# A change to a kernel

A Trainium2 kernel in Tile. Each change is traced through the code before it is run; then its result is given, and at the end why.

## The inputs

From the reference program:

~~~python
D_MODEL = 1024
BATCH = 1
SEQ = 256
DEPTH = 2
GRID_W = 64
CTX_LEN = 256
HEAD_DIM = 64
A_HEADS = (D_MODEL // HEAD_DIM) // 2
A_KV_HEADS = 2
A_WIDTH = A_HEADS * HEAD_DIM
B_HEADS = (D_MODEL // HEAD_DIM) // 2
B_WIDTH = B_HEADS * HEAD_DIM
DECAY_LORA = 64
ICLR_LORA = 64
GATE_LORA = 128
C_HEADS = D_MODEL // HEAD_DIM
C_KV_HEADS = 4
C_WIDTH = C_HEADS * HEAD_DIM
WINDOW = 128
Q_BLOCK = 128
D_FF = 2816
N_MOD = 9
ROPE_THETA = 10000.0
EPS = 1e-6
GN_EPS = 64e-5
NEG_BIG = -1e30
A_COLS = A_WIDTH + 2 * A_KV_HEADS * HEAD_DIM
A_SPLITS = (A_WIDTH, A_WIDTH + A_KV_HEADS * HEAD_DIM)
RWKV_COLS = 3 * B_WIDTH + 2 * DECAY_LORA + 2 * ICLR_LORA + GATE_LORA
RWKV_SPLITS = (B_WIDTH, 2 * B_WIDTH, 3 * B_WIDTH, 3 * B_WIDTH + 2 * DECAY_LORA,
               3 * B_WIDTH + 2 * DECAY_LORA + 2 * ICLR_LORA)
EVEN_COLS = A_COLS + RWKV_COLS
ODD_COLS = C_WIDTH + 2 * C_KV_HEADS * HEAD_DIM
ODD_SPLITS = (C_WIDTH, C_WIDTH + C_KV_HEADS * HEAD_DIM)
ATTN_QBLOCK = 128
def setup_inputs(seed=0):
    out = dict(first_inputs(seed))
    for name, value in second_inputs(seed + 1).items():
        if name != "x":
            out[name + "_2"] = value
    return out
def setup_inputs(seed=0):
    import zlib
    import numpy as np
    out = dict(_drawn_inputs(seed))
    spreads = {}
    factors = {'q_gain': 8.0,
     'k_gain': 8.0,
     'rwkv_w2': 4.206,
     'rwkv_k_k': 6.811,
     'rwkv_k_a': 4.948,
     'rwkv_gn_w': 8.0,
     'rwkv_gn_b': 8.0,
     'sink': 8.0,
     'l0_norm_2': 5.519,
     'l0_b_mod_2': 3.897,
     'l0_mla_q_norm_2': 8.0,
     'l0_mla_w_uq_2': 4.408,
     'l0_mla_kv_norm_2': 8.0,
     'l0_mlstm_conv_b_2': 64.0,
     'l0_mlstm_b_i_2': 63.922,
     'l0_mlstm_norm_2': 6.803,
     'l1_norm_2': 3.949,
     'l1_b_mod_2': 4.035,
     'l1_gla_norm_2': 8.0,
     'l1_na_rpb_2': 8.0}
    for name, (base, spread) in spreads.items():
        noise = np.random.default_rng([zlib.crc32(name.encode()), seed]).standard_normal(out[name].shape)
        drawn = base * np.exp(spread * noise) if base else spread * noise
        out[name] = __import__('jax').numpy.asarray(drawn.astype(out[name].dtype))
    for name, factor in factors.items():
        out[name] = (out[name] * factor).astype(out[name].dtype)
    return out
~~~

## The kernel

This version passes the check below. Parts that the changes do not touch are left out, as marked.

~~~python
from contextlib import ExitStack
import numpy as np
import concourse.bass as bass
import concourse.tile as tile
from concourse import mybir
F32 = mybir.dt.float32
F32R = mybir.dt.float32r
AF = mybir.ActivationFunctionType
ALU = mybir.AluOpType
AX = mybir.AxisListType
PSUM = bass.MemoryType.PSUM
D = 1024
# ... lines 13 to 16 left out
LAT = slice(0, 256)
CTX = slice(256, 512)
BOTH = slice(0, 512)
def weave(*gens):
    gens = [g if isinstance(g, tuple) else (g, 1) for g in gens]
    while gens:
        for g in list(gens):
            for _ in range(g[1]):
                try:
                    next(g[0])
                except StopIteration:
                    gens.remove(g)
                    break
# ... lines 30 to 34 left out
class Net:
# ... lines 36 to 43 left out
        self.hp = p("h", 1)
# ... lines 45 to 48 left out
    def setup(self):
        nc = self.nc
        self.par = {}
        small, at = self.load(self.const, "small"), 0
# ... lines 53 to 63 left out
        self.one = self.const.tile([128, 1], F32, name="one")
        nc.gpsimd.memset(self.one, 1.0)
        self.ident = self.par["ident"]
# ... lines 67 to 74 left out
        for k, src in (("a", "c_a"), ("b", "c_b")):
# ... lines 76 to 83 left out
        self.par[name] = t
# ... lines 85 to 98 left out
    def wload(self, w, r0, kt, c0, n):
        nc = self.nc
        _, raw = self.wraw(w[r0:r0 + kt * 128, c0:c0 + n].rearrange("(k p) n -> p k n", p=128), kt, n)
# ... lines 102 to 111 left out
    def proj(self, h, w, c0, ncols, n, done, r0=0, kt=KD, tok=slice(0, 512)):
        hi, lo = h
        step = 1024 // kt // 128 * 128
        for b in range(0, ncols, step):
            nb = min(step, ncols - b)
# ... lines 117 to 128 left out
        for s, _ in segs:
# ... lines 130 to 134 left out
    def proj_t(self, h, w, c0, ncols, toks, done, kt=KD):
# ... lines 136 to 138 left out
        for k0 in range(0, kt, step):
            wh, wl = self.wload(w, k0 * 128, step, c0, ncols)
            for t in toks:
                if k0 == 0:
                    q[t] = self.psa.tile([128, 512], F32, tag="a", name="ps_pt")
                sl = slice(t * 128, t * 128 + 128)
# ... lines 145 to 148 left out
    def mod_steps(self, name, w, fixes, gain=None):
# ... lines 150 to 152 left out
        for g in range((nch_all + 3) // 4):
# ... lines 154 to 191 left out
            sl = slice(g * 16, g * 16 + 4 * nch)
# ... lines 193 to 212 left out
        for _ in range(n):
# ... lines 214 to 223 left out
    def rstd(self, src, ngroups, ones, ntok, eps, dst, psp=None, scale=1.0):
# ... lines 225 to 230 left out
        nc.scalar.activation(dst, v, AF.Sqrt, bias=eps, scale=scale)
# ... lines 232 to 234 left out
    def stats(self, X, seg, bank=None):
        nc, pool = self.nc, self.normp
        bank = bank or (lambda name: self.psn.tile([128, 512], F32, tag="n", name=name))
# ... lines 238 to 252 left out
    def ahead(self, seg, bank=None):
# ... lines 254 to 289 left out
    def second(self, mod):
# ... lines 291 to 319 left out
        rs = [p.tile([128, 256], F32, tag=f"nacc{z}", name="nrs") for z in range(2)]
# ... lines 321 to 323 left out
        nc.vector.tensor_tensor(gg, g, self.M["s0"][:, 0, 8:16], ALU.mult)
# ... lines 325 to 329 left out
    def residual(self, ps, m, name, j, segs, X=None):
        X = self.X if X is None else X
# ... lines 332 to 334 left out
    def ffn(self, l, f, name, j, segs, ticks, before=lambda: None, tail=lambda: None):
# ... lines 336 to 338 left out
        with ExitStack() as es:
# ... lines 340 to 359 left out
            for half, pairs in enumerate((range(0, 6), range(6, 11))):
# ... lines 361 to 377 left out
                rest = 4 if two and half else 0
                wide = 8 // (nk - 8)
                side = {}
                def blocks(m):
                    r = pairs[0] * 256
                    if m % wide == 0:
                        side[0] = self.wload(w_out, r + 1024, nk - 8, m * 128, wide * 128)
                    c = slice(m % wide * 128, m % wide * 128 + 128)
# ... lines 386 to 391 left out
                for m in range(8 - rest):
                    b = blocks(m)
                    product(*b, slice(0, n))
# ... lines 395 to 406 left out
    def even_mixer(self, segs, ring):
        nc, tc = self.nc, self.tc
        w = self.i["even_w_in"]
        with ExitStack() as es:
# ... lines 411 to 416 left out
            for name in ("em_par", "em_lora", "em_mask"):
# ... lines 418 to 422 left out
            rt = T("rt", [128, 4, 512])
            qt = [T(f"q{m}", [128, 512]) for m in range(4)]
            lg = T("lg", [128, 512])
            c0 = T("c0", [128, 15])
            nc.vector.tensor_tensor(c0, mu[:, 0], mu[:, 1], ALU.add)
# ... lines 428 to 434 stand in the diff
            lora = [T(f"lora{j}", [128, 512]) for j in range(2)] + [lg]
            ka, kb = T("ka", [128, 512]), T("kb", [128, 512])
            va = T("va", [128, 4, 128])
            def shift(j, ps, out):
                v = lambda t: t.rearrange("p (s t) -> p s t", s=2)
# ... lines 440 to 442 left out
            with e2:
                pp = e2.enter_context(tc.tile_pool(name="emp", bufs=1))
# ... lines 445 to 451 left out
                def done_k(m, ps):
# ... lines 453 to 455 left out
                    self.rstd(sq, 2, self.par["head"], 512, self.eps[:, 0:1], kkr[:, m])
                def done_qk(dst, gain):
                    def f(m, ps):
                        d = dst[m]
                        sq = pp.tile([128, 512], F32, tag="t", name="qsq", bufs=2)
                        nc.scalar.activation(sq, ps, AF.Square)
                        r = pp.tile([128, 4, 2], F32, tag="qr", name="qr", bufs=2)
                        self.rstd(sq, 2, self.par["head64"], 512, self.eps[:, 0:1], r)
                        raw = pp.tile([128, 512], F32, tag="t2", name="qraw", bufs=2)
                        nc.scalar.activation(raw, ps, AF.Copy, scale=gain)
                        rb = self.psx.tile([128, 512], F32, tag="x", name="ps_qr")
                        self.bcast_heads(pp, rb, r)
                        nc.vector.tensor_tensor(d, raw, rb, ALU.mult)
                        self.rope1(d[:, :256], LAT)
                    return f
                def done_v(m, ps):
                    raw = pp.tile([128, 512], F32, tag="t2", name="vraw", bufs=2)
                    nc.scalar.copy(raw, ps)
                    tr = self.psx.tile([128, 512], F32, tag="x", name="ps_vt")
                    for t in range(4):
                        nc.tensor.transpose(tr[:, t * 128:(t + 1) * 128], raw[:, t * 128:(t + 1) * 128], self.ident)
                    nc.vector.tensor_copy(va.rearrange("p t f -> p (t f)"), tr)
# ... lines 478 to 483 left out
                self.proj(h, w, 768, 512, 512, lambda m, ps: shift(m, ps, rt[:, m]))
                self.proj(h, w, 1792, 512, 512, lambda m, ps: shift(8 + m, ps, vt[:, m]))
# ... lines 486 to 488 left out
            def out(e3, pb):
                parts = []
                def place(k):
                    if k % 4 == 0:
                        parts.append([pool.tile([128, 4, 512], F32R, tag=tag, name=f"o{n}", bufs=b)
                                      for n, pool, tag, b in (("h", front, "kt" if k else "vt", 1), ("l", pb, "AR", 2))])
# ... lines 495 to 504 left out
    def attend(self, p, pss, pst, pso, heads, q0s, n, q, k, v, scale, out, pre=None, sink=None, ahead=2, reverse=False, ring=True):
# ... lines 506 to 508 left out
        E, PT = {}, {}
        def scores(u):
# ... lines 511 to 524 left out
            if sink is not None:
# ... lines 526 to 529 left out
            E[u] = e
        def turn(u, i):
            m, par, b = u
            e = E.pop(u)
# ... lines 534 to 536 left out
            tr = pst.tile([128, 512], F32, tag="t", name="ps_ptr")
            for j in range(nk):
                nc.tensor.transpose(tr[:, j * 128:(j + 1) * 128], e[:, j * 128:(j + 1) * 128], self.ident)
            src = tr[:, :n].rearrange("p (k q) -> p k q", k=nk)
            src = src[:, :, ::-1] if reverse else src
            nc.scalar.copy(PT[m, par][:, :nk, b * 128:(b + 1) * 128], src)
        def values(m):
            o = pso.tile([128, 512], F32, tag="o", name="ps_o")
            for j in range(nk):
                for par in range(2):
                    nc.tensor.matmul(o[64 * par:64 * par + 64, :nq], v(2 * m + par, j), PT[m, par][:, j, :nq],
                                     start=j == 0, stop=j == nk - 1, tile_position=(0, 64 * par))
            out(m, o[:, :nq])
        per = 2 * len(q0s)
# ... lines 551 to 563 left out
    def global_attention(self, p, pss, pst, pso, qt, ka, kb, va):
        nc = self.nc
        rows = lambda h: slice(64 * (h % 2), 64 * (h % 2) + 64)
        for st, n0, nk in ((0, 0, 4), (1, 256, 2)):
            yield from self.attend(
                p, pss, pst, pso, range(4), (st * 256, st * 256 + 128), nk * 128,
# ... lines 570 to 572 left out
                lambda m, o: nc.vector.tensor_copy(qt[m][:, st * 256:st * 256 + 256], o), ring=False)
    def rwkv(self, es, er, front, rt, kt, vt, lora, kkr, E, attention, out):
        nc, tc = self.nc, self.tc
        pr, lw, mk = self.par["em_par"], self.par["em_lora"], self.par["em_mask"]
        w0 = pr[:, 32:40].rearrange("p (d m) -> p d m", d=2)
        a0 = pr[:, 40:48].rearrange("p (d m) -> p d m", d=2)
        k_k, k_a, r_k, gn_w, gn_b = (pr[:, 48 + 4 * z:52 + 4 * z] for z in range(5))
        w2, a2, g2 = lw[:, 0], lw[:, 1], lw[:, 2]
        mgm = mk[:, 0:128].rearrange("p (d t) -> p d t", d=2)
        lev = mk[:, 128:320].rearrange("p (l d t) -> p l d t", l=3, d=2)
        eye = mk[:, 320:352]
# ... lines 584 to 594 stand in the diff
            half0 = pf.tile([128, 16], F32, name="half0")
            half = pf.tile([128, 1], F32, name="half")
            nc.gpsimd.memset(half, 0.5)
            nc.vector.tensor_scalar(half0, pr[:, 32:48], 0.5, None, ALU.mult)
            ka1 = pf.tile([128, 8], F32, name="ka1")
# ... lines 600 to 603 left out
            nc.gpsimd.memset(c3(reset)[:, :, 0:1], 0.0)
            nc.gpsimd.memset(EC[:, :, :, 0:1], 1.0)
            for m in range(4):
# ... lines 607 to 611 left out
                nc.vector.scalar_tensor_tensor(rk, rt[:, m], r_k[:, m:m + 1], kt[:, m], ALU.mult, ALU.mult)
                yield
                for d in range(2):
                    step = 1 - 2 * d
                    rows = slice(64 * d, 64 * d + 64)
                    z = [psf.tile([128, 512], F32, tag="f", name="ps_z") for _ in range(2)]
                    nc.tensor.matmul(z[0], w2[rows, m * 128:m * 128 + 128], lora[0][rows], start=True, stop=True)
                    nc.tensor.matmul(z[1], a2[rows, m * 128:m * 128 + 128], lora[1][rows], start=True, stop=True)
                    sg, th, cs, E, Ei = (F(n) for n in ("sg", "th", "cs", "E", "Ei"))
                    j = d * 4 + m
                    nc.scalar.activation(sg, z[0], AF.Tanh, scale=0.5, bias=half0[:, j:j + 1])
                    nc.scalar.activation(th, z[1], AF.Tanh, scale=0.5, bias=half0[:, 8 + j:9 + j])
                    nc.scalar.activation(sg, sg, AF.Identity, scale=0.5, bias=half[:, 0:1])
                    nc.vector.tensor_tensor_scan(cs[:, ::step], reset, sg[:, ::step], 0.0, ALU.mult, ALU.add)
                    nc.scalar.activation(E, cs, AF.Exp, scale=-kap)
# ... lines 627 to 633 stand in the diff
                        nc.gpsimd.tensor_copy(EC[:, d, m, 8:9], e3[:, 15:16, 31])
                        nc.gpsimd.tensor_copy(EC[:, d, m, 9:16], e3[:, 0:7, 31])
                    else:
                        a_, b_, first = slice(0, 31), slice(1, 32), 31
# ... lines 638 to 661 stand in the diff
            weave(attention(e2), features(pf, psf))
        er.close()
        p = es.enter_context(tc.tile_pool(name="rwb", bufs=1))
        psp = es.enter_context(tc.tile_pool(name="psp", bufs=1, space=PSUM))
        psw = ew.enter_context(tc.tile_pool(name="psw", bufs=1, space=PSUM))
# ... lines 667 to 824 stand in the diff
            like = lambda t, v: t.rearrange("p m (a t) -> p m a t", a=v.shape[2])
            banks = list(banks)
            def Q(name):
                banks.append(banks.pop(0))
                return P(banks[-1], name)
            rv, kv = sel(rt), sel(kt)
            gv = sel(lora[2].unsqueeze(1))[:, 0]
            yc = Q("ps_yc")
# ... lines 833 to 838 left out
            self.rstd(flat(sq), 2, self.par["head64"], 512, self.eps[:, 1:2], r, Q)
            yield
            rb = Q("ps_yr")
            self.bcast_heads(p, rb, r, "ysq")
            nc.vector.tensor_tensor(flat(ycs), flat(ycs), rb, ALU.mult)
            b = Q("ps_g2")
# ... lines 845 to 851 left out
                    nc.vector.tensor_scalar(ycs[:, m], ycs[:, m], gn_w[:, m:m + 1], gn_b[:, m:m + 1], ALU.mult, ALU.add)
            nc.vector.tensor_tensor(like(ycs, rv), like(ycs, rv), kv, ALU.add)
            nc.vector.tensor_tensor(rv, like(ycs, rv), like(b.rearrange("p (m t) -> p m t", m=4), rv), ALU.mult)
            yield
# ... lines 856 to 862 stand in the diff
            if J in (4, 5):
                g.append(readout(span(128 * J - 256), "t"))
            weave(*g)
            U = Un
        ew.close()
        self.spare = lambda name: P("t", name)
        g = out(es, p)
        weave(chain(7, U), readout(span(64), "t"), until(g, "late"))
        weave(readout(ends, ("t", "c", "s0", "s1")))
        weave(g)
# ... lines 873 to 882 left out
    def odd_mixer(self, segs):
        nc, tc = self.nc, self.tc
        w = self.i["odd_w_in"]
        with ExitStack() as es:
# ... lines 887 to 902 left out
            with e2:
                pp = e2.enter_context(tc.tile_pool(name="omp", bufs=1))
                h = self.modulated(mod, segs)
                def done_k(m, ps):
                    nc.scalar.copy(ka[m], ps[:, :384])
                    self.rope1(ka[m][:, :128], slice(128, 256))
                    nc.vector.tensor_copy(kb[m][64:128], ka[m][0:64])
                    nc.vector.tensor_copy(kb[m][0:64], ka[m][64:128])
                def done_q(m, ps):
                    nc.scalar.copy(qt[m], ps[:, :256])
# ... lines 913 to 915 left out
                self.proj(h, w, 1024, 256, 384, done_k, tok=slice(128, 512))
                self.proj_t(h, w, 1280, 256, range(1, 4), lambda t, ps: nc.scalar.copy(va[:, t - 1], ps[:, :256]))
# ... lines 918 to 928 left out
    def mla_mlstm(self, segs):
        nc, tc = self.nc, self.tc
        w = self.i["l0_w_in_2"]
        with ExitStack() as es:
            front = p = es.enter_context(tc.tile_pool(name="s0", bufs=1))
# ... lines 934 to 945 left out
            R = lambda tag, n: p.tile([128, n, 512], F32R, tag=tag, name="l" + tag)
# ... lines 947 to 950 left out
            with ExitStack() as e2:
                pp = e2.enter_context(tc.tile_pool(name="s0p", bufs=1))
                self.psum(e2, 5, 1, 0, 2)
                h, finish = self.second(mod)
                S = lambda tag, shape, bufs=1: pp.tile(shape, F32, tag=tag, name=tag, bufs=bufs)
# ... lines 956 to 1072 left out
    def mlstm_gates(self, S, ps, tmp, bias, gt, gT, em, off):
# ... lines 1074 to 1090 left out
        half = (slice(0, 32), slice(32, 64))
        for d in range(2):
            st = 1 - 2 * d
# ... lines 1094 to 1098 left out
        for j in range(4):
            m2 = S("gm_", [64, 1], 2)
            for d in range(2):
                o = self.ORDER[d][j]
                st = 1 - 2 * d
# ... lines 1104 to 1128 left out
        for st, n0, nk in ((1, 256, 2), (0, 0, 4)):
# ... lines 1130 to 1135 left out
    def mlstm(self, es, front, Gl, gT, em, off, mqk, mv, mo, z, gain):
        nc, tc = self.nc, self.tc
        p = es.enter_context(tc.tile_pool(name="ml", bufs=1))
        pss = es.enter_context(tc.tile_pool(name="mls", bufs=2, space=PSUM))
        psg = es.enter_context(tc.tile_pool(name="mlg", bufs=1, space=PSUM))
        psh = es.enter_context(tc.tile_pool(name="mlh", bufs=1, space=PSUM))
        self.spare = lambda name: pss.tile([128, 512], F32, tag="s", name=name)
        T = lambda name, shape, bufs=1: p.tile(shape, F32, tag=name, name=name, bufs=bufs)
        tri = self.par["l0_mask"].rearrange("p (d t) -> p d t", d=2)
# ... lines 1145 to 1147 left out
        for h in range(4):
            W = []
            for d in range(2):
                r, o = 32 * d + h, self.ORDER[d]
                G = psg.tile([128, 512], F32, tag="g", name="ps_gl")
# ... lines 1153 to 1207 left out
    def gla_na(self, segs):
        nc, tc = self.nc, self.tc
        w = self.i["l1_w_in_2"]
        with ExitStack() as es:
            front = p = es.enter_context(tc.tile_pool(name="s1", bufs=1))
# ... lines 1213 to 1227 left out
            nb = T("nb", [128, 8, 6, 64])
            with ExitStack() as e2:
                pp = e2.enter_context(tc.tile_pool(name="s1p", bufs=1))
# ... lines 1231 to 1233 left out
                def twice(dst, n, scale):
                    def done(m, ps):
                        for par in range(2):
                            d = dst[2 * m + par]
                            rw = slice(64 * par, 64 * par + 64)
# ... lines 1239 to 1271 left out
                for i in range(2):
                    for hd in range(8):
                        src = bass.AP(tensor=rpb.tensor, offset=rpb.offset + hd * 465 + (4 + i) * 31 - 48, ap=[[1, 64], [31, 6], [1, 64]])
# ... lines 1275 to 1298 left out
    def gla(self, es, front, gq, gk, ls, gv, z, gain):
        nc, tc = self.nc, self.tc
        p = es.enter_context(tc.tile_pool(name="gl", bufs=1))
        psg = es.enter_context(tc.tile_pool(name="glg", bufs=3, space=PSUM))
        pso = es.enter_context(tc.tile_pool(name="glo", bufs=1, space=PSUM))
        T = lambda name, shape, bufs=1: p.tile(shape, F32, tag=name, name=name, bufs=bufs)
        half = (slice(0, 64), slice(64, 128))
        tau = 1 / 16
        one = T("one", [128, 256])
# ... lines 1308 to 1313 left out
        mask = self.par["l1_mask"].rearrange("p (l t) -> p l t", t=128)
        big = self.hp.tile([128, 32, 256], F32, tag="h", name="QK")
        Q, K = ([big[:, 8 * i + l] for l in range(7)] for i in range(2))
# ... lines 1317 to 1320 left out
        for h in range(4):
            b, bs = T("b", [128, 256]), T("bs", [128, 256])
            B = T("B", [128, 2])
            for d in range(2):
                st = 1 - 2 * d
# ... lines 1326 to 1349 left out
            E = T("E", [128, 2, 256])
# ... lines 1351 to 1358 left out
            ks = T("ks", [128, 2, 128])
# ... lines 1360 to 1386 left out
            A = T("A", [128, 2, 256], 2)
            for l in range(-1, 7):
# ... lines 1389 to 1394 left out
                dst = A.rearrange("p k (u t) -> p (k u) t", t=128)[:, 0::3]
# ... lines 1396 to 1424 left out
    def out_proj(self, name, src, w, mod, j, segs):
        nc, tc = self.nc, self.tc
        n = sum(s.stop - s.start for s, _ in segs)
        with ExitStack() as e2:
            pp = e2.enter_context(tc.tile_pool(name=name, bufs=1))
# ... lines 1430 to 1435 left out
    def out_halves(self, es, src, place, early, w, mod, j, segs, tail=lambda: None):
# ... lines 1437 to 1440 left out
        def prepare(ks):
            for k in ks:
                hi[k], lo[k] = place(k)
                self.split(hi[k], lo[k], src[k], "a" if k % 2 else "v", "v")
        def part(ks, ms, first):
            for m2 in ms[::2]:
                wh, wl = self.wload(w, ks[0] * 128, 4, m2 * 128, 256)
                for m in (m2, m2 + 1):
                    if first:
                        q[m] = self.psa.tile([128, 512], F32, tag="a", name="ps_pr")
                    sl = slice(128 * (m - m2), 128 * (m - m2) + 128)
# ... lines 1452 to 1466 left out
        if end == 6:
            ks = list(early) + late
# ... lines 1469 to 1471 left out
            for s, i in segs:
                for m in (6, 7):
                    sl = slice(128 * (m - 6), 128 * (m - 6) + 128)
# ... lines 1475 to 1481 left out
    def run(self, upto=99, frm=0):
# ... lines 1483 to 1486 left out
        m0 = self.mod_steps("0", self.i["w_mod"][0], fx)
# ... lines 1488 to 1494 left out
                      self.mod_steps("s0", self.i["l0_w_mod_2"], fs, "l0_norm"), self.mod_steps("s1", self.i["l1_w_mod_2"], fs, "l1_norm")]
# ... lines 1496 to 1536 left out
        dst = self.X[:, :, LAT]
        if upto == 9:
            self.final(self.par["gains"][:, 8:16], lambda k, t: nc.scalar.copy(self.X[:, k, LAT], t))
# ... lines 1540 to 1552 left out
PARAMS = {"c_a": (8, 2), "c_b": (8, 2), "b0": (72,), "b1": (72,), "bs0": (24,), "bs1": (24,), "sel": (16,), "ident": (128,), "mean1024": (1,), "head": (2,),
          "head64": (2,), "block": (128,), "centre": (128,), "swap": (128,), "gains": (16,), "l0_norm": (8,), "l1_norm": (8,)}
def layout(I):
    A = {}
    f = lambda a: np.ascontiguousarray(np.asarray(a))
    col = lambda a: np.asarray(a).reshape(-1, 128).T
    A["x0"] = f(np.concatenate([np.asarray(I["x"])[0].T, np.asarray(I["ctx"])[0].T], axis=1).reshape(8, 128, 512).transpose(1, 0, 2))
    A["x2"] = f(np.asarray(I["ctx_2"])[0].T.reshape(8, 128, 256).transpose(1, 0, 2))
    A["c_a"] = f(np.stack([col(I["c"]), col(I["c_ctx"])], axis=-1))
    A["c_b"] = f(np.stack([col(I["c_2"]), col(I["c_ctx_2"])], axis=-1))
# ... lines 1563 to 1565 left out
    sel = np.zeros((128, 16), np.float32)
# ... lines 1567 to 1571 left out
    A["ident"] = np.eye(128, dtype=np.float32)
    A["mean1024"] = np.full((128, 1), 1 / 1024, np.float32)
    head = np.kron(np.eye(2), np.ones((64, 1))).astype(np.float32)
    A["head"], A["head64"] = head, head / 64
    A["block"] = head @ head.T
    A["centre"] = np.eye(128, dtype=np.float32) - A["block"] / 64
    A["swap"] = np.eye(128, dtype=np.float32)[np.arange(128) ^ 1]
    pos = np.arange(256)
    inv = np.float32(10000.0) ** (-np.arange(16, dtype=np.float32) / np.float32(16))
    ang = np.concatenate([(pos // 64).astype(np.float32)[:, None] * inv, (pos % 64).astype(np.float32)[:, None] * inv], axis=1)
    feat = np.arange(128) % 64
    cos, sin = np.cos(ang).T[feat // 2], np.sin(ang).T[feat // 2]
    A["rope1"] = f(np.stack([cos, np.where(feat % 2 == 0, -1, 1)[:, None] * sin], axis=1).astype(np.float32))
    g1 = lambda n: np.asarray(I[n])[0]
    A["em_par"] = f(np.concatenate([
        np.tile(g1("q_gain"), 2)[:, None], np.tile(g1("k_gain"), 2)[:, None], col(g1("rwkv_mu")), col(g1("rwkv_w0")), col(g1("rwkv_a0")),
        col(g1("rwkv_k_k")), col(g1("rwkv_k_a")), col(g1("rwkv_r_k")), col(g1("rwkv_gn_w")), col(g1("rwkv_gn_b"))], axis=1))
    A["em_lora"] = f(np.stack([g1("rwkv_w2").reshape(128, 512), g1("rwkv_a2").reshape(128, 512), g1("rwkv_g2")], axis=1))
    s_, t_ = np.arange(32)[:, None], np.arange(32)[None, :]
    tri = [s_ < t_, s_ <= t_, s_ > t_, s_ >= t_]
    lev = []
# ... lines 1593 to 1599 stand in the diff
    win = np.where(j_ > p_, np.float32(-1e30), np.float32(0))
    sink = np.zeros((128, 2, 16, 2), np.float32)
    sink[..., 0] = g1("sink")
    sink[:, 0, :, 1] = -1e30
    sink[:, 1, :, 1] = np.log(np.arange(1, 129, dtype=np.float32))[:, None]
    A["om_par"] = f(np.concatenate([win, sink.reshape(128, 64)], axis=1))
    A["gains"] = f(np.concatenate([col(I["final_gain"]), col(I["final_norm_2"])], axis=1))
    A["l0_norm"], A["l1_norm"] = f(col(I["l0_norm_2"])), f(col(I["l1_norm_2"]))
    ws = np.zeros((1024, 224), np.float32)
    l0w = np.asarray(I["l0_w_in_2"])
    gb = np.zeros((128, 4), np.float32)
# ... lines 1611 to 1617 left out
    A["l0_par"] = f(np.concatenate([
        np.zeros((128, 8), np.float32), col(I["l0_mla_q_norm_2"]), col(I["l0_mla_kv_norm_2"]), np.zeros((128, 3), np.float32),
        col(I["l0_mlstm_conv_b_2"]), col(I["l0_mlstm_norm_2"]), gb, col(np.asarray(I["l0_mlstm_conv_w_2"]))], axis=1))
    A["l0_mask"] = f(np.where(np.concatenate([p_ > j_, p_ < j_], axis=1), np.float32(1e30), np.float32(0)))
    inv = np.float32(1) / np.float32(10000.0) ** (np.arange(8, dtype=np.float32) / np.float32(8))
    ang = np.concatenate([(pos // 64).astype(np.float32)[:, None] * inv, (pos % 64).astype(np.float32)[:, None] * inv], axis=1)
    i_ = np.arange(32)
    ci = i_ // 16 * 8 + i_ % 8
    rope2 = np.zeros((96, 2, 256), np.float32)
# ... lines 1627 to 1629 left out
    A["perm2"] = np.concatenate([np.zeros((64, 32)), np.eye(32)[i_ ^ 8]]).astype(np.float32)
    A["l1_par"] = f(np.concatenate([
        col(I["l1_gla_norm_2"]), np.asarray(I["l1_gla_b_gate_2"]).reshape(2, 4, 64).transpose(0, 2, 1).reshape(128, 4)], axis=1))
    gw = np.zeros((64, 4, 128), np.float32)
    ws = np.zeros((1024, 64), np.float32)
    for d in range(2):
        gw[32 * d:32 * d + 16, :, 64 * d:64 * d + 64] = np.asarray(I["l1_gla_w_gate_2"])[d].reshape(16, 4, 64)
        ws[:, 32 * d:32 * d + 16] = np.asarray(I["l1_w_in_2"])[:, 1024 + 16 * d:1040 + 16 * d]
    A["l1_gate"], A["l1_w_s"] = gw.reshape(64, 512), ws
    m = [p_ == j_] + [((p_ >> l) != (j_ >> l)) & ((p_ >> l + 1) == (j_ >> l + 1)) for l in range(7)]
    A["l1_mask"] = f(np.concatenate(m, axis=1).astype(np.float32))
    A["anti"] = f(np.eye(128, dtype=np.float32)[::-1])
    qc, kc = 63 - np.arange(128)[:, None] % 64, np.arange(64)[None, :]
    c0 = np.clip(qc - 8, 0, 48)
    A["na_mask"] = np.where((kc >= c0) & (kc < c0 + 16), np.float32(0), np.float32(-1e31))
    for k in ("l1_w_in_2", "l1_w_out_2", "l1_na_rpb_2", "l0_w_in_2", "l0_mla_w_uq_2", "l0_mla_w_ukv_2", "l0_w_out_2"):
        A[k] = f(I[k])
    for k in ("w_mod", "ffn_in", "ffn_out", "l0_w_mod_2", "l1_w_mod_2"):
        A[k] = f(I[k])
    A["small"] = f(np.concatenate([A.pop(k).reshape(128, -1) for k in PARAMS], axis=1))
# ... lines 1650 to 1661 left out
~~~

## The check

Each version is built for the chip and then run in the instruction-level simulator with its race detector on. The run must end, and the outputs must be finite and agree with the reference within bounds. A version can fail by a data race, a semaphore race, a deadlock, NaN or inf, wrong values, a read of memory that it has not written, or a refusal by the build. The simulator fills memory that was never written with NaN and refuses most reads of bytes that still belong to an earlier tile. Tile gives a tile its slot at its first write; tiles of one tag take their slots in the order in which the code first writes them, while other ready work may be reordered; a deadlock over slots is found when the kernel is built. The race detector takes semaphore waits and drains, with what follows from them, as order. Queue order serves between TensorE's matmuls and transposes, except in the row-tile case below; on another engine it does not order a compute instruction's write after an earlier compute instruction's read, whatever the distance. It also counts as data races, when nothing orders them, two engines on one PSUM bank and 32-partition quadrant, reads included; two matmuls from different row tiles of one tiling mode into one bank and quadrant; and two Pool instructions in which different Q7 cores both read or both write the same 16 partitions, the cores being counted from each operand's start partition. A wait on an engine's compute instruction covers its earlier compute instructions. Most reads of SBUF or PSUM bytes last written under another tensor's name are refused, padding included.

## Change 1, to the kernel above

~~~diff
--- before.py
+++ after.py
@@ -428,7 +428,7 @@
             nc.vector.tensor_scalar(c0, c0, -1.0, 1.0, ALU.mult, ALU.add)
             kkr = T("kkr", [128, 4, 4, 2])
             kt, vt = (p.tile([128, 4, 512], F32, tag=n, name=n) for n in ("kt", "vt"))
-            E = T("EC", [128, 2, 4, 16]), T("EC1", [128, 2, 2, 2, 4, 16])
+            E = T("EC", [128, 2, 4, 16])
             er = es.enter_context(ExitStack())
             p = er.enter_context(tc.tile_pool(name="emr", bufs=1))
             self.load(p, "rope1")
@@ -584,11 +584,11 @@
         kap = float(np.exp(-0.5))
         ew = es.enter_context(ExitStack())
         T = lambda name, shape, bufs=1: p.tile(shape, F32, tag=name, name=name, bufs=bufs)
-        ARw = self.hp.tile([128, 2, 2, 4, 512], F32, tag="h", name="ARw")
+        ARw = self.hp.tile([128, 2, 4, 16, 2, 32], F32, tag="h", name="ARw")
         spare = [self.wtile(tag, F32) for tag in ("wr", "wh", "wl") for _ in range(3)]
         BKw = [[spare[4 * d + m].rearrange("p (c a t) -> p c a t", a=2, t=32) for m in range(4)] for d in range(2)]
         ZT, ZM = spare[8][:, 256:512], spare[8][:, 512:1024].rearrange("p (x c) -> p x c", x=2)
-        EC, EC1 = E
+        EC = E
         c3 = lambda t: t.rearrange("p (k t) -> p k t", t=32)
         def features(pf, psf):
             F = lambda name, bufs=1: pf.tile([128, 512], F32, tag=name, name=name, bufs=bufs)
@@ -627,7 +627,7 @@
                     nc.scalar.activation(Ei, cs, AF.Exp, scale=kap)
                     yield
                     e3, kk3 = c3(E), c3(kk)
-                    al = c3(ARw[:, d, 0, m])
+                    al = ARw[:, d, m, :, 0]
                     if d == 0:
                         a_, b_, first = slice(1, 32), slice(0, 31), 0
                         nc.gpsimd.tensor_copy(EC[:, d, m, 1:8], e3[:, 8:15, 31])
@@ -638,24 +638,19 @@
                         nc.gpsimd.tensor_copy(EC[:, d, m, 1:16], e3[:, 15:0:-1, 0])
                     nc.vector.tensor_tensor(al[:, :, a_], kk3[:, :, a_], e3[:, :, b_], ALU.mult)
                     nc.gpsimd.tensor_copy(al[:, :, first], kk3[:, :, first])
-                    nc.vector.tensor_tensor(ARw[:, d, 1, m], rt[:, m], E, ALU.mult)
-                    be, ka_ = (1, 0) if m % 2 == 0 else (0, 1)
+                    nc.vector.tensor_tensor(ARw[:, d, m, :, 1], c3(rt[:, m]), e3, ALU.mult)
                     t1, t2 = F("t1"), F("t2")
                     nc.gpsimd.tensor_scalar(t1, th, 0.5, 0.5, ALU.mult, ALU.add)
                     nc.gpsimd.tensor_tensor(t1, t1, kk, ALU.mult)
-                    nc.vector.tensor_tensor(BKw[d][m][:, :, be], c3(t1), c3(Ei), ALU.mult)
+                    nc.vector.tensor_tensor(BKw[d][m][:, :, 1], c3(t1), c3(Ei), ALU.mult)
                     nc.scalar.activation(t2, th, AF.Identity, scale=ka1[:, m:m + 1], bias=ka1[:, 4 + m:5 + m])
                     nc.gpsimd.tensor_tensor(t2, t2, kt[:, m], ALU.mult)
-                    nc.vector.tensor_tensor(BKw[d][m][:, :, ka_], c3(t2), c3(Ei), ALU.mult)
+                    nc.vector.tensor_tensor(BKw[d][m][:, :, 0], c3(t2), c3(Ei), ALU.mult)
                     yield
                 b = psf.tile([128, 512], F32, tag="f", name="ps_b")
                 nc.tensor.matmul(b, self.par["block"], rk, start=True, stop=True)
                 nc.vector.tensor_tensor(kt[:, m], b, vt[:, m], ALU.mult)
                 yield
-            for par in range(2):
-                one = self.par["head"][:, par:par + 1]
-                for ar in range(2):
-                    nc.vector.tensor_scalar(EC1[:, par, :, ar], EC, one, None, ALU.mult)
         with ExitStack() as e2:
             pf = e2.enter_context(tc.tile_pool(name="rwf", bufs=1))
             psf = e2.enter_context(tc.tile_pool(name="psf", bufs=3, space=PSUM))
@@ -667,158 +662,148 @@
         P = lambda tag, name, bufs=1: (psw if tag in "gw" else psp).tile([128, 512], F32, tag=tag, name=name, bufs=bufs)
         C0 = lambda J: ((2 * J + 8) % 16, 14 - 2 * J)
         WT = T("WT", [128, 256])
+        half = [slice(64 * x, 64 * x + 64) for x in range(2)]
+        Q = lambda b: slice(32 * b, 32 * b + 32)
+        VS = [T(f"VS{i}", [128, 2, 2, 4, 64]) for i in range(4)]
+        qz = lambda par, k: 2 * par + k
+        def turn_v():
+            for i, t in enumerate((2, 3, 0, 1)):
+                (nc.gpsimd if i % 2 else nc.vector).memset(VS[i], 0.0)
+                sl = slice(128 * t, 128 * t + 128)
+                tr = P("t" if i % 2 else "c", "ps_v")
+                for m in range(4):
+                    nc.tensor.transpose(tr[:, m * 128:m * 128 + 128], vt[:, m, sl], self.ident)
+                nc.scalar.copy(vt[:, :, sl], tr.rearrange("p (m f) -> p m f", m=4))
+                if i:
+                    yield
         def prepare(J, U):
             AR = U["AR"] = T("AR", [128, 2, 2, 2, 4, 64], 2)
-            MG = U["MG"] = T("MG", [128, 2, 2, 4, 64], 2)
-            TM = U["TM"] = T("TM", [128, 2, 4, 128], 2)
-            VU = U["VU"] = T("VU", [128, 2, 4, 128], 2)
-            Z = U["Z"] = T("Z", [128, 2, 2, 2, 32], 2)
+            TM = U["TM"] = T("TM", [128, 2, 2, 4, 64], 2)
+            Z = U["Z"] = T("Z", [128, 2, 4, 32], 2)
             c = C0(J)
-            Gv = [P("g", "ps_g", 2).rearrange("p (d m t) -> p d m t", d=2, m=4) for _ in range(2)]
-            for d in range(2):
-                for m in range(4):
-                    for k in range(2):
-                        ck = c[d] + k
+            G = [P("g", "ps_g", 2) for _ in range(2)]
+            Gv = [t.rearrange("p (d m t) -> p d m t", d=2, m=4) for t in G]
+            for k in range(2):
+                for d in range(2):
+                    for m in range(4):
                         for par in range(2):
-                            rw = slice(64 * par, 64 * par + 64)
-                            nc.tensor.matmul(Gv[par][64 * k:64 * k + 64, d, m], BKw[d][m][rw, ck].rearrange("p a t -> p (a t)"),
-                                             ARw[rw, d, :, m, 32 * ck:32 * ck + 32], start=True, stop=True, tile_position=(64 * par, 64 * k))
+                            rw = half[par]
+                            nc.tensor.matmul(Gv[k][half[1 - par], d, m], BKw[d][m][rw, c[d] + k].rearrange("p a t -> p (a t)"),
+                                             ARw[rw, d, m, c[d] + k].rearrange("p a t -> p (a t)"), start=True, stop=True, tile_position=(64 * par, 64 * (1 - par)))
                 yield
-            for par in range(2):
-                nc.vector.tensor_tensor(MG[:, :, par], Gv[par], mgm.unsqueeze(2).to_broadcast([128, 2, 4, 64]), ALU.mult)
-            N = spare[8][:, 0:256].rearrange("p (d r m t) -> p d r m t", d=2, r=2, m=2)
-            for q in range(4):
-                od = 1 - q % 2
-                src = MG[32 * q:32 * q + 32, :, :, od::2, 0:32].rearrange("p d r m t -> p (d r) m t")
-                dst = N[32 * q:32 * q + 32].rearrange("p d r m t -> p (d r) m t")
-                (nc.scalar.copy if q % 2 else nc.vector.tensor_copy)(dst, src)
-            f = lambda t: t.rearrange("p d r m t -> p (d r m t)")
+            N = spare[8][:, 0:256].rearrange("p (d m t) -> p d m t", d=2, m=4)
+            for k in range(2):
+                for par in range(2):
+                    (nc.scalar.copy if par else nc.vector.tensor_copy)(N[Q(qz(par, k))], Gv[k][Q(3 - 2 * par), :, :, 0:32])
+            f = lambda t: t.rearrange("p d m t -> p (d m t)")
             def masked(l):
-                nb = T("Nb", [128, 2, 2, 2, 32])
-                b4 = lambda t: t.rearrange("p d r m t -> p d (r m) t")
-                nc.gpsimd.tensor_tensor(b4(nb), b4(N), lev[:, l].unsqueeze(2).to_broadcast([128, 2, 4, 32]), ALU.mult)
+                nb = T("Nb", [128, 2, 4, 32])
+                nc.gpsimd.tensor_tensor(nb, N, lev[:, l].unsqueeze(2).to_broadcast([128, 2, 4, 32]), ALU.mult)
                 return nb
             n1 = masked(0)
-            b8 = lambda t: t.rearrange("p d r m t -> p (d r m) t")
-            nc.vector.tensor_tensor(ZM[:, 0].rearrange("p (x t) -> p x t", t=32), eye.unsqueeze(1).to_broadcast([128, 8, 32]), b8(n1), ALU.subtract)
-            yield
+            nc.vector.tensor_tensor(ZM[:, 0].rearrange("p (x t) -> p x t", t=32), eye.unsqueeze(1).to_broadcast([128, 8, 32]), n1.rearrange("p d m t -> p (d m) t"), ALU.subtract)
+            for k in range(2):
+                for par in range(2):
+                    rw = half[1 - par]
+                    nc.vector.tensor_tensor(AR[rw, par, k], Gv[k][rw], mgm[rw].unsqueeze(2).to_broadcast([64, 2, 4, 64]), ALU.mult)
+                yield
             for d in range(2):
                 tr = P("t", "ps_tm")
                 for m in range(4):
                     nc.tensor.transpose(tr[:, m * 128:m * 128 + 128], BKw[d][m][:, c[d]:c[d] + 2].rearrange("p k a t -> p (k a t)"), self.ident)
-                nc.scalar.copy(TM[:, d].rearrange("p m f -> p (m f)"), tr)
+                trv = tr.rearrange("p (m r f) -> p m r f", m=4, r=2)
+                for k in range(2):
+                    for par in range(2):
+                        nc.scalar.copy(TM[half[1 - par], k, d], trv[half[k], :, par])
                 yield
-                vd = T("vd", [128, 4, 2, 2, 32])
-                vs = vt[:, :, 32 * c[d]:32 * c[d] + 64].rearrange("p m (k t) -> p m k t", t=32)
-                for u in range(2):
-                    (nc.gpsimd.tensor_copy if u else nc.scalar.copy)(vd[:, :, :, u], vs)
-                tr = P("t", "ps_v")
-                for m in range(4):
-                    nc.tensor.transpose(tr[:, m * 128:m * 128 + 128], vd[:, m].rearrange("p k u t -> p (k u t)"), self.ident)
-                nc.scalar.copy(VU[:, d].rearrange("p m f -> p (m f)"), tr)
+                for k in range(2):
+                    ck = c[d] + k
+                    v = vt[Q(ck % 4), :, ck // 4 * 128:ck // 4 * 128 + 128]
+                    for par in range(2):
+                        nc.gpsimd.tensor_copy(VS[(2 * J + (1 - k if d else k)) % 4][Q(2 - 2 * par), par, d], v[:, :, 64 * par:64 * par + 64])
+                for par in range(2):
+                    rw = half[par]
+                    o = AR[rw, par, :, d].rearrange("p k m x -> p m k x")
+                    i0 = ARw[rw, d, :, c[d]:c[d] + 2].rearrange("p m k a t -> p m k (a t)")
+                    e = EC[rw, d, :, 2 * J:2 * J + 2]
+                    e = (e[:, :, ::-1] if d else e).unsqueeze(3).to_broadcast([64, 4, 2, 64])
+                    nc.vector.tensor_tensor(o, i0, e, ALU.mult)
                 yield
-                for par in range(2):
-                    v = lambda t: t.rearrange("p (k t) -> p k t", t=32)
-                    o = AR[:, d, par].rearrange("p a m (k t) -> p (a m) k t", t=32)
-                    i0 = ARw[:, d].rearrange("p a m t -> p (a m) t")[:, :, 32 * c[d]:32 * c[d] + 64].rearrange("p x (k t) -> p x k t", t=32)
-                    e = EC1[:, par, d].rearrange("p a m j -> p (a m) j")[:, :, 2 * J:2 * J + 2]
-                    e = (e[:, :, ::-1] if d else e).unsqueeze(3).to_broadcast([128, 8, 2, 32])
-                    nc.vector.tensor_tensor(o, i0, e, ALU.mult)
             for l in (1, 2):
                 nb = f(masked(l))
                 WX = [P("w", "ps_w", 2) for _ in range(2)]
-                half = [slice(128 * d, 128 * d + 128) for d in range(2)]
+                cols = [slice(128 * d, 128 * d + 128) for d in range(2)]
                 def each(d, out, lhsT, rhs):
                     for b in range(4):
                         for q in range(4):
                             rw, cl = slice(32 * q, 32 * q + 32), slice(128 * d + b * 32, 128 * d + b * 32 + 32)
                             nc.tensor.matmul(out(rw, b), lhsT[rw, cl], rhs(rw, cl), start=True, stop=True, tile_position=(32 * q, 32 * q))
                 for d in range(2):
-                    nc.vector.transpose(ZT[:, half[d]], ZM[:, 0, half[d]])
+                    nc.vector.transpose(ZT[:, cols[d]], ZM[:, 0, cols[d]])
                     each(d, lambda rw, b: WX[d][rw, b * 32:b * 32 + 32], ZT, lambda rw, cl: nb[rw, cl])
-                    nc.vector.transpose(WT[:, half[d]], WX[d][:, 0:128])
-                    nc.scalar.copy(ZM[:, 1, half[d]], WX[d][:, 0:128])
+                    nc.vector.transpose(WT[:, cols[d]], WX[d][:, 0:128])
+                    nc.scalar.copy(ZM[:, 1, cols[d]], WX[d][:, 0:128])
                 yield
                 for d in range(2):
                     each(d, lambda rw, b: WX[d][rw, 128:384].rearrange("p (x c) -> p x c", x=2)[:, :, b * 32:b * 32 + 32], WT, lambda rw, cl: ZM[rw, :, cl])
-                    nc.vector.tensor_tensor(ZM[:, 0, half[d]], ZM[:, 0, half[d]], WX[d][:, 128:256], ALU.subtract)
-                    nc.vector.transpose(WT[:, half[d]], WX[d][:, 256:384])
+                    nc.vector.tensor_tensor(ZM[:, 0, cols[d]], ZM[:, 0, cols[d]], WX[d][:, 128:256], ALU.subtract)
+                    nc.vector.transpose(WT[:, cols[d]], WX[d][:, 256:384])
                 yield
                 for d in range(2):
                     each(d, lambda rw, b: WX[d][rw, 384 + b * 32:416 + b * 32], WT, lambda rw, cl: ZM[rw, 0, cl])
-                    x, p_ = WX[d][:, 384:512], ZM[:, 0, half[d]]
+                    x, p_ = WX[d][:, 384:512], ZM[:, 0, cols[d]]
                     if l == 1:
                         nc.vector.tensor_tensor(p_, p_, x, ALU.add)
                     else:
-                        nc.vector.scalar_tensor_tensor(f(Z)[:, half[d]], x, -1.0, p_, ALU.mult, ALU.subtract)
+                        nc.vector.scalar_tensor_tensor(f(Z)[:, cols[d]], x, -1.0, p_, ALU.mult, ALU.subtract)
                 yield
-        state = {}
-        quads = [[(d, 2 * mp + o, par) for d in range(2) for o in range(2)] for mp in range(2) for par in range(2)]
-        pairs = [(d, m, par) for m in range(4) for par in range(2) for d in range(2)]
+        order = [(d, m, par) for m in range(4) for par in range(2) for d in range(2)]
         def chain(J, U):
-            AR, MG, TM, VU, Z = (U[n] for n in ("AR", "MG", "TM", "VU", "Z"))
+            AR, TM, Z = (U[n] for n in ("AR", "TM", "Z"))
             c = C0(J)
             for i in range(2):
                 pos = 2 * J + i
-                S = state.get("S")
-                hf = (i, 1 - i)
-                hr = [slice(64 * x, 64 * x + 64) for x in hf]
-                cr = [slice(32 * x, 32 * x + 32) for x in hf]
-                quad = lambda d, m: 2 * hf[d] + 1 - m % 2
-                Q = lambda b: slice(32 * b, 32 * b + 32)
-                pr_ = [slice(64 * r, 64 * r + 64) for r in range(2)]
-                RU = P("c", "ps_ru")
-                R, Ups = (RU[:, 256 * z:256 * z + 256].rearrange("p (m r v) -> p m r v", m=2, r=2) for z in range(2))
-                for four in quads:
-                    for d, m, par in four:
-                        b, kq = quad(d, m), 2 * hf[d] + m % 2
-                        nc.tensor.matmul(R[Q(b), m // 2, par], MG[Q(kq), d, par, m, 0:32], VU[Q(kq), d, m, par * 64:par * 64 + 64],
-                                         start=True, stop=S is None, tile_position=(32 * kq, 32 * b))
-                    for d, m, par in four if S is not None else ():
-                        b = quad(d, m)
-                        nc.tensor.matmul(R[Q(b), m // 2, par], AR[:, d, par, 0, m, cr[d]], S[:, d, m], start=False, stop=True, tile_position=(0, 32 * b))
-                rs = T("rs", [128, 2, 2, 64], 2)
-                nc.vector.tensor_copy(rs.rearrange("p m r v -> p (m r v)"), RU[:, 0:256])
+                S, Sn = VS[pos % 4], VS[(pos + 1) % 4]
+                ks = (i, 1 - i)
+                RY, ups, st = P("c", "ps_ru"), P("s0", "ps_u"), P("s1", "ps_st")
+                R = RY[:, 0:256].rearrange("p (m v) -> p m v", m=4)
+                Y = RY[:, 256:512].rearrange("p (d m t) -> p d m t", d=2, m=4)
+                up, Sv = (t.rearrange("p (d m v) -> p d m v", d=2, m=4) for t in (ups, st))
+                for d, m, par in order:
+                    b = qz(par, ks[d])
+                    nc.tensor.matmul(R[Q(b), m], AR[:, par, ks[d], d, m, 0:32], S[:, par, d, m], start=True, stop=True, tile_position=(0, 32 * b))
+                rs = T("rs", [128, 4, 64], 2)
+                nc.vector.tensor_copy(rs, R)
                 yield
-                for d, m, par in sum(quads, []):
-                    b = quad(d, m)
-                    nc.tensor.matmul(Ups[Q(b), m // 2, par], Z[Q(b), d, par, m // 2], rs[Q(b), m // 2, par], start=True, stop=True, tile_position=(32 * b, 32 * b))
+                for d, m, par in order:
+                    b, u = qz(par, ks[d]), 3 - 2 * par
+                    nc.tensor.matmul(up[Q(u), d, m], Z[Q(b), d, m], rs[Q(b), m], start=True, stop=True, tile_position=(32 * b, 32 * u))
+                for par in range(2):
+                    u = Q(3 - 2 * par)
+                    (nc.scalar.copy if par else nc.vector.tensor_copy)(S[u, par], up[u])
+                yield
+                for d, m, par in order:
+                    h = half[1 - par]
+                    nc.tensor.matmul(Sv[half[par], d, m], TM[h, ks[d], d, m], S[h, par, d, m], start=True, stop=True, tile_position=(64 * (1 - par), 64 * par))
+                if pos:
+                    se = T("se", [128, 2, 4, 64])
+                for par in range(2):
+                    rw = half[par]
+                    if pos:
+                        nc.gpsimd.tensor_tensor(se[rw], S[rw, par], EC[rw, :, :, pos:pos + 1].to_broadcast([64, 2, 4, 64]), ALU.mult)
+                        nc.vector.tensor_tensor(Sn[rw, par], se[rw], Sv[rw], ALU.add)
+                    else:
+                        nc.vector.tensor_copy(Sn[rw, par], Sv[rw])
+                yield
+                for d, m, par in order:
+                    nc.tensor.matmul(Y[half[par], d, m], S[:, par, d, m], AR[:, par, ks[d], d, m, 32:64], start=True, stop=True, tile_position=(0, 64 * par))
                 for d in range(2):
-                    for od in range(2):
-                        b = quad(d, od)
-                        (nc.scalar.copy if od else nc.vector.tensor_copy)(VU[Q(b), d, od::2], Ups[Q(b)].rearrange("p m r v -> p m (r v)"))
-                yield
-                SY = [P(f"s{d}", "ps_st") for d in range(2)]
-                Sv = [t[:, 0:256].rearrange("p (m v) -> p m v", m=4) for t in SY]
-                Yv = [t[:, 256:384].rearrange("p (m t) -> p m t", m=4) for t in SY]
-                for d, m, par in pairs:
-                    nc.tensor.matmul(Sv[d][pr_[par], m], TM[hr[d], d, m, par * 64:par * 64 + 64], VU[hr[d], d, m, par * 64:par * 64 + 64],
-                                     start=True, stop=True, tile_position=(64 * hf[d], 64 * par))
-                Sn = T("S", [128, 2, 4, 64], 2)
-                if S is not None:
-                    se = T("se", [128, 2, 4, 64])
-                    nc.gpsimd.tensor_tensor(se, S, EC[:, :, :, pos:pos + 1].to_broadcast([128, 2, 4, 64]), ALU.mult)
-                for d in range(2):
-                    if S is None:
-                        nc.vector.tensor_copy(Sn[:, d], Sv[d])
-                    else:
-                        nc.vector.tensor_tensor(Sn[:, d], se[:, d], Sv[d], ALU.add)
-                state["S"] = Sn
-                yield
-                for m0 in range(4):
-                    four = pairs[4 * m0:4 * m0 + 4]
-                    for d, m, par in four if S is not None else ():
-                        nc.tensor.matmul(Yv[d][pr_[par], m], S[:, d, m], AR[:, d, par, 1, m, cr[d]], start=True, stop=False, tile_position=(0, 64 * par))
-                    for d, m, par in four:
-                        nc.tensor.matmul(Yv[d][pr_[par], m], VU[hr[d], d, m, par * 64:par * 64 + 64], MG[hr[d], d, par, m, 32:64],
-                                         start=S is None, stop=True, tile_position=(64 * hf[d], 64 * par))
-                for d in range(2):
-                    ck = c[d] + hf[d]
+                    ck = c[d] + ks[d]
                     yo = rt[:, :, 32 * ck:32 * ck + 32]
                     if pos % 8 < 4:
-                        nc.scalar.copy(yo, Yv[d])
+                        nc.scalar.copy(yo, Y[:, d])
                     else:
-                        nc.vector.tensor_tensor(yo, yo, Yv[d], ALU.add)
+                        nc.vector.tensor_tensor(yo, yo, Y[:, d], ALU.add)
                 yield
         def readout(sel, banks):
             flat = lambda t: t.rearrange("p m t -> p (m t)")
@@ -856,7 +841,7 @@
         span = lambda t0: lambda t: t[:, :, t0:t0 + 128].unsqueeze(2)
         ends = lambda t: t[:, :, 0:256].rearrange("p m (a t) -> p m a t", a=4)[:, :, 0::3]
         U = {}
-        weave(prepare(0, U))
+        weave(turn_v(), prepare(0, U))
         for J in range(7):
             Un = {}
             g = [chain(J, U), (prepare(J + 1, Un), 2)]
@@ -1593,7 +1578,10 @@
     for b, w in ((1, 2), (2, 8), (8, 32)):
         u = (s_ < t_) & (s_ // b != t_ // b) & (s_ // w == t_ // w)
         lev += [u, u.T]
-    A["em_mask"] = f(np.tile(np.concatenate(tri + lev + [s_ == t_], axis=1).astype(np.float32), (4, 1)))
+    mask = np.tile(np.concatenate(tri + lev + [s_ == t_], axis=1).astype(np.float32), (4, 1)).reshape(2, 2, 32, -1)
+    for d in range(2):
+        mask[:, 1, :, 64 * d:64 * d + 32] = 0
+    A["em_mask"] = f(mask.reshape(128, -1))
     A["even_w_in"], A["even_w_out"] = f(g1("even_w_in")), f(g1("even_w_out"))
     A["odd_w_in"], A["odd_w_out"] = f(g1("odd_w_in")), f(g1("odd_w_out"))
     p_, j_ = np.arange(128)[:, None], np.arange(128)[None, :]
~~~

### Trace

**1. Hunks in order.**
- 428: `EC1` is dropped; `E` is `EC` alone.
- 584: `ARw` (tag `h`) becomes `[128,2,4,16,2,32]`, still 8192 floats per partition.
- 627–655: `al` and the r-part move to the new layout; `BKw` is fixed at k in a=0, b in a=1; the `EC1` loop goes.
- 662: new `half`, `Q`, `qz`, four SBUF tiles `VS0..3`, and `turn_v` (memsets, transposes of `vt` through PSUM tags `t`/`c`, copy back into `vt`).
- `prepare`: `MG`, `VU`, `vd` go; `G[k]` (tag `g`) is now indexed by chunk k instead of par; `N`, `AR`, `TM`, `VS` are filled anew.
- l loop: `half` is renamed `cols`.
- `chain`: rewritten on `RY` (`c`), `ups` (`s0`), `st` (`s1`); state lives in `VS`.
- 841: `weave(turn_v(), prepare(0, U))`.
- 1578: mask columns `64d:64d+32` are zeroed in the odd quadrants.

**2. `features`.** `al = ARw[:, d, m, :, 0]` is `[128,16,32]` like `kk3`; `ARw[:, d, m, :, 1]` matches `e3`. Both a-halves are written for every d, m. The removed `EC1` block carried only its own reads of `EC`; the new readers of `EC` read the same tile. No fault here.

**3. PSUM count.** Tags `g` 2, `w` 2, `t`, `c`, `s0`, `s1` 1 each: 8 banks, each tile `[128,512]` fp32, one bank.

**4. `turn_v`.** Tags for i=0..3: `c`, `t`, `c`, `t`; each `tr` is fully written by four transposes and read by one ScalarE copy. With `if i: yield`, round 1 runs i=0,1 (t=2,3), round 2 t=0, round 3 t=1. `prepare(0)` yields after k=0, k=1, then twice in the `AR` loop, once after `TM`, so its first `VS` write comes in round 6, after all memsets and turns. Read of `vt`: J=0, d=0, c=8: ck=8 gives quadrant 0, columns 256:384, the block t=2 holding tokens 256..287. The index is right.

**5. G matmuls: do two row tiles write one bank and quadrant?** Before, the bank was `Gv[par]` and the row tile `64*par`, one row tile per bank. Now the output is `Gv[k][half[1 - par], d, m]` with `tile_position=(64 * par, 64 * (1 - par))`. par=0: rows 0, partitions 64..127; par=1: rows 64, partitions 0..63. Both row tiles share bank `G[k]` but never a quadrant, so this one closes on `half[1 - par]`.

**6. Readers of `G[k]`.** VectorE copies quadrant 3, ScalarE quadrant 1, then VectorE reads both halves for `AR`. ScalarE and VectorE meet on quadrant 1 within one tile, a two-engine pair that Tile serialises. `N[Q(qz)]` takes quadrants 0,2 (k=0) and 1,3 (k=1), all four before `masked(0)`.

**7. `AR` and `TM` writers.** `AR[half[1-par], par, k]` comes from G; `AR[half[par], par, :, d]` from `ARw*EC`, whose two SBUF inputs both start at `rw`. Together they cover all 128 partitions for each par. `TM[half[1-par], k, d]` takes `trv[half[k], :, par]`: both halves, all k and d, with only ScalarE reading `tr`.

**8. `VS` ring.** d=0,k: slot `(2J+k)%4`; d=1: slot `(2J+1-k)%4`, matching `ks=(i,1-i)`. `prepare(J+1)` writes slots 2J+2, 2J+3 while `chain(J)` uses 2J, 2J+1 and writes `Sn` into 2J+2 at `half[par]`; v lands at `Q(2-2par)` in the other half, so the bytes are disjoint. At pos=15 `Sn` is `VS0`, harmless. The memset supplies zero state at pos 0 and finite values in quadrant `3-2par`, where the zeroed mask cancels them for `R`. The v copy is a Pool instruction from `Q(ck%4)` to `Q(2-2par)`, 32 partitions at 32-aligned starts; with cores counted from each operand's start, cores 0,1 take the same 16 partitions each time, in `se[rw]` likewise with cores 0..3, although `se` reads `S[0:64,0]` and the copies write other par columns.

**9. `R` matmuls.** `tile_position=(0, 32*b)`, K=128, one row tile. pos=0, `ks=(0,1)`: b = 0,1 (par 0, d 0,1), 2,3 (par 1). Each (quadrant, m) is written once; `rs` copies a fully written `[128,4,64]`.

**10. `up` matmuls: do two row tiles write one bank and quadrant?** The lines are `b, u = qz(par, ks[d]), 3 - 2 * par` and `matmul(up[Q(u), d, m], Z[Q(b), d, m], rs[Q(b), m], ..., tile_position=(32 * b, 32 * u))`. `up` is a view of the single bank `ups` (tag `s0`). `order` runs d fastest. For pos=0:
- (d0,m0,par0): b=0, u=3, row tile 0, partitions 96..127, columns 0:64.
- (d1,m0,par0): b=1, u=3, row tile 32, partitions 96..127, columns 256:320.
- (d0,m0,par1): b=2, u=1, row tile 64, partitions 32..63.
- (d1,m0,par1): b=3, u=1, row tile 96, partitions 32..63.

The first two are adjacent 32×32 matmuls from row tiles 0 and 32 into bank `s0`, quadrant 3; the next two repeat this on quadrant 1. At pos=1, `ks=(1,0)`, b runs 1,0,3,2 with the same pairing, and so on through pos=15. The replaced loop used `(32*b, 32*b)`, and `each` uses `(32*q, 32*q)`: there each quadrant has one row tile.

**11. What orders the pair?** Both wait on `rs` (one VectorE copy) and `Z`, written earlier. No wait joins them, and no instruction stands between them. The Trainium skill, "PSUM — Partial Sum Buffer", states that different row tiles may not access one bank at once, that software must synchronise them, and that a different address in the same bank and quadrant still collides. The Trainium skill, "TensorE: Matmul & The Clock Gate", states that matmuls in distinct row groups run concurrently, starting a few ns apart. The check excludes queue order across row tiles and counts this pair as a data race. It arises on every schedule, first in `chain(0)` at pos 0.

**12. Remaining places.** `Sv[half[par]]` uses row tile `64*(1-par)`: one row tile per quadrant pair. `Y` uses `(0, 64*par)` with K=128, one row tile, into columns 256:512 of `RY`, after the VectorE read of `R` that Tile orders. `S[u, par]` is written from `up[u]` before the `Sv` and `Y` reads. `Sn = se + Sv` has one PSUM input. Slots: `readout(..., "t")` is woven with `prepare` on tag `t`, where `prepare` never holds `tr` across a yield; part of `readout` is left out. SBUF gains 4×4 KiB for `VS` and loses `MG` 8, `VU` 8, `vd` 2, `S` 4, `EC1` 2 KiB, a net fall.

**13. Weighing.** No printed operand is illegal, space shrinks, and no slot cycle shows, so the build is expected to succeed. All new reads have a prior writer under the same name. The `up` matmuls of step 10 put row tiles 0 and 32 into one bank and quadrant with nothing between them; this is certain and is met at the first chain step, before any value comparison. The forecast is a data race.

Verdict before the run: it fails with a data race (chance of passing: 5 in 100).

### Result

The version failed with a data race.

~~~text
PsumBankConflict: PSUM bank conflict (core 0): PE WRITE(ps_u_5465) and the earlier PE WRITE(ps_u_5465) both use PSUM bank 2, partitions 96-127, and nothing orders them: the earlier instruction is PE instruction #3162 and engine PE is only synchronized with PE instructions through #3155. PSUM collision: two Tensor Engine matmuls from different row tiles (stationary operands at SBUF partitions 0 and 32, tiling mode 32x32) write the same PSUM bank quadrant (partitions 96-127 and 96-127) without ordering. The PE array runs different row tiles of one tiling mode concurrently; on trn2 this is NRT error 1004 (PSUM_COLLISION) at 4 or more fp32 columns per matmul and silently wrong sums at 1-2 columns.
Prior Instruction I-5522 :  PE Matmult wait:S[DVE_49]>=634 out=[dt.float32@ps_u_5465_set+49152:[[512, 32], [1, 64]]] in=[dt.float32@rs_5483_set:[[256, 32], [1, 64]], dt.float32@Z_5150_set:[[256, 32], [1, 32]]] start_tensor_calc=True stop_tensor_calc=True tile_size=(32, 32) tile_position=(0, 96) 
Current Instruction I-5523 :  PE Matmult wait:S[DVE_49]>=635 out=[dt.float32@ps_u_5465_set+49408:[[512, 32], [1, 64]]] in=[dt.float32@rs_5483_set+8192:[[256, 32], [1, 64]], dt.float32@Z_5150_set+8320:[[256, 32], [1, 32]]] start_tensor_calc=True stop_tensor_calc=True tile_size=(32, 32) tile_position=(32, 96) 
~~~

## Trying a fix

Step 10 of the trace found this fault and step 11 its missing order: PE instructions I-5522 and I-5523 write `ps_u_5465`, partitions 96-127, from row tiles 0 and 32. A repair must give each `d` its own bank. Separately, the Pool copies and `se` of step 8 start at partition 64 or elsewhere while `masked` starts at 0, so different cores can share partitions.

~~~diff
--- before.py
+++ after.py
@@ -721,5 +721,5 @@
                     v = vt[Q(ck % 4), :, ck // 4 * 128:ck // 4 * 128 + 128]
                     for par in range(2):
-                        nc.gpsimd.tensor_copy(VS[(2 * J + (1 - k if d else k)) % 4][Q(2 - 2 * par), par, d], v[:, :, 64 * par:64 * par + 64])
+                        nc.scalar.copy(VS[(2 * J + (1 - k if d else k)) % 4][Q(2 - 2 * par), par, d], v[:, :, 64 * par:64 * par + 64])
                 for par in range(2):
                     rw = half[par]
@@ -766,8 +766,8 @@
                 S, Sn = VS[pos % 4], VS[(pos + 1) % 4]
                 ks = (i, 1 - i)
-                RY, ups, st = P("c", "ps_ru"), P("s0", "ps_u"), P("s1", "ps_st")
+                RY, SY = P("c", "ps_ru"), [P(f"s{d}", "ps_st") for d in range(2)]
                 R = RY[:, 0:256].rearrange("p (m v) -> p m v", m=4)
                 Y = RY[:, 256:512].rearrange("p (d m t) -> p d m t", d=2, m=4)
-                up, Sv = (t.rearrange("p (d m v) -> p d m v", d=2, m=4) for t in (ups, st))
+                up, Sv = ([t[:, 256 * z:256 * z + 256].rearrange("p (m v) -> p m v", m=4) for t in SY] for z in range(2))
                 for d, m, par in order:
                     b = qz(par, ks[d])
@@ -778,12 +778,13 @@
                 for d, m, par in order:
                     b, u = qz(par, ks[d]), 3 - 2 * par
-                    nc.tensor.matmul(up[Q(u), d, m], Z[Q(b), d, m], rs[Q(b), m], start=True, stop=True, tile_position=(32 * b, 32 * u))
+                    nc.tensor.matmul(up[d][Q(u), m], Z[Q(b), d, m], rs[Q(b), m], start=True, stop=True, tile_position=(32 * b, 32 * u))
                 for par in range(2):
                     u = Q(3 - 2 * par)
-                    (nc.scalar.copy if par else nc.vector.tensor_copy)(S[u, par], up[u])
+                    for d in range(2):
+                        (nc.scalar.copy if par else nc.vector.tensor_copy)(S[u, par, d], up[d][u])
                 yield
                 for d, m, par in order:
                     h = half[1 - par]
-                    nc.tensor.matmul(Sv[half[par], d, m], TM[h, ks[d], d, m], S[h, par, d, m], start=True, stop=True, tile_position=(64 * (1 - par), 64 * par))
+                    nc.tensor.matmul(Sv[d][half[par], m], TM[h, ks[d], d, m], S[h, par, d, m], start=True, stop=True, tile_position=(64 * (1 - par), 64 * par))
                 if pos:
                     se = T("se", [128, 2, 4, 64])
@@ -791,8 +792,10 @@
                     rw = half[par]
                     if pos:
-                        nc.gpsimd.tensor_tensor(se[rw], S[rw, par], EC[rw, :, :, pos:pos + 1].to_broadcast([64, 2, 4, 64]), ALU.mult)
-                        nc.vector.tensor_tensor(Sn[rw, par], se[rw], Sv[rw], ALU.add)
-                    else:
-                        nc.vector.tensor_copy(Sn[rw, par], Sv[rw])
+                        nc.vector.tensor_tensor(se[rw], S[rw, par], EC[rw, :, :, pos:pos + 1].to_broadcast([64, 2, 4, 64]), ALU.mult)
+                    for d in range(2):
+                        if pos:
+                            nc.vector.tensor_tensor(Sn[rw, par, d], se[rw, d], Sv[d][rw], ALU.add)
+                        else:
+                            nc.vector.tensor_copy(Sn[rw, par, d], Sv[d][rw])
                 yield
                 for d, m, par in order:
~~~

Within bank `s0` or `s1` each quadrant now receives `up` from one row tile per position; `Sv` follows in the other 256 columns after the copies, which Tile orders by bank. PSUM stays at eight banks. `se` and the v copies leave Pool, so no partial-partition Pool instruction remains in the chain. The risks are an order that Tile does not give between the two tiling modes, and a value error that the race hid. Chance of passing: 77 in 100.

The patched version passed the check.

The pass bears out the bank split, a cure on trn2 rules though not run on a chip. "A repair must" is too strong: `(32 * b, 32 * b)`, with the shift left to the copies, also gives one row tile per quadrant. Of "each quadrant", `up` reaches only 1 and 3. No run named the Pool hazard; those hunks give up Pool's share of the work. `Sv` now also waits for `up` copies in its bank.

## Why change 1 failed

The rule is in the message and in the Trainium skill, "PSUM — Partial Sum Buffer": different row tiles of one tiling mode must not write one bank and quadrant unordered, even at disjoint columns. The earlier kernel kept to it in the matmuls into `Ups` with `tile_position=(32 * b, 32 * b)`, where each output quadrant has a single row tile.

By the message and the skill, a chip reports error 1004 for such writes of 4 or more fp32 columns; these write 64 (not run).

The trace in hindsight. The forecast of a data race was right, and by the real cause. Step 10 decided it and step 11 supplied the rule; both hold.

Step 12's slot remark rested partly on left-out lines of `readout`; the build went through, so the failing version has no slot cycle. The trace forecast no second fault, and the run named none.

The patched version keeps the shared `G` banks, the `VS` ring and the mask, so its pass settles in the simulator the doubts of steps 5 to 7 and the ring and mask of step 8. It moves the v copies and `se` off Pool, so its pass says nothing of them on Pool. Step 8's remark on the cores is false: cores 0 and 1 do not take the same partitions each time. The v copies write from partition 64 for par 0 and from 0 for par 1, and `se[rw]` starts at 0 or 64, while full-height Pool instructions such as `masked` serve partitions 64 and up with cores 4 to 7. Whether any such pair was left unordered was not traced.

To carry over. When a change lets the row and column of a `tile_position` come from different indices, list (row tile, bank, output quadrant) for the loop's matmuls and check that no bank and quadrant receives two row tiles of one tiling mode without a wait or an explicit drain that orders them. Disjoint columns do not separate them.
